# A change to a kernel

A Trainium2 kernel in Tile. Each change is traced through the code before it is run; then its result is given, and at the end why.

## The inputs

From the reference program:

~~~python
D_MODEL = 2048
BATCH = 1
SEQ = 256
DEPTH = 1
ATT_PATTERNS = ((128, 1), (512, 4), (2048, 16))
N_GROUPS_A = len(ATT_PATTERNS)
HEADS_PER_GROUP = 8
HEAD_DIM = 64
N_HEADS_A = N_GROUPS_A * HEADS_PER_GROUP
QKV_WIDTH_A = N_HEADS_A * HEAD_DIM
WIDTH_A = HEADS_PER_GROUP * HEAD_DIM
ATT_BLOCK = 128
N_REL_BUCKETS = 32
REL_MAX_DIST = 2048
NEG_INF = -1e30
CHUNK = 128
WIDTH_B = 768
N_GROUPS_B = 6
GROUP_B = WIDTH_B // N_GROUPS_B
WIDTH_C = 768
SSM_GROUP = 16
N_GROUPS_C = WIDTH_C // SSM_GROUP
SSM_STATE = 64
DT_MIN = 1e-3
DT_MAX = 1e-1
N_BRANCH = 3
D_FF = -(-8 * D_MODEL // (3 * 256)) * 256
ALPHA = (2 * DEPTH) ** 0.25
BETA = (8 * DEPTH) ** -0.25
IN_SPLIT = (QKV_WIDTH_A, QKV_WIDTH_A, QKV_WIDTH_A, 2 * WIDTH_B, WIDTH_C, N_BRANCH * D_MODEL)
IN_COLS = sum(IN_SPLIT)
kernel_name = 'hybrid_dilated_attn_gmlp_s5_deepnorm'
_first_inputs = setup_inputs
_narrow_inputs = setup_inputs
~~~

The reference program's inputs, by name, type and shape:

~~~text
x: float32 [1, 256, 2048]
w_in: float32 [1, 2048, 13056]
b_in: float32 [1, 13056]
rel_bias: float32 [32, 24]
sgu_ln_g: float32 [1, 768]
sgu_ln_b: float32 [1, 768]
w_s: float32 [1, 6, 128, 128]
b_s: float32 [1, 6, 128]
lam_re: float32 [1, 48, 64]
lam_im: float32 [1, 48, 64]
log_dt: float32 [1, 48]
b_re: float32 [1, 48, 64, 16]
b_im: float32 [1, 48, 64, 16]
c_re: float32 [1, 48, 16, 64]
c_im: float32 [1, 48, 16, 64]
d_skip: float32 [1, 768]
w_glu: float32 [1, 768, 768]
b_glu: float32 [1, 768]
w_pa: float32 [1, 512, 2048]
w_pb: float32 [1, 768, 2048]
w_pc: float32 [1, 768, 2048]
w_o: float32 [1, 2048, 2048]
ln1_g: float32 [1, 2048]
ln1_b: float32 [1, 2048]
w_ffn_in: float32 [1, 2048, 11264]
w_ffn_out: float32 [1, 5632, 2048]
ln2_g: float32 [1, 2048]
ln2_b: float32 [1, 2048]
~~~

## The kernel

This version passes the check below. Parts that the changes do not touch are left out, as marked.

~~~python
import math
from contextlib import ExitStack
import numpy as np
import concourse.bass as bass
import concourse.tile as tile
from concourse import mybir
from concourse._compat import with_exitstack
F32 = mybir.dt.float32
F32R = mybir.dt.float32r
I32 = mybir.dt.int32
AF = mybir.ActivationFunctionType
ALU = mybir.AluOpType
D = 2048
S = 256
H = 8
KD = D // 128
# ... lines 17 to 20 left out
L_TAB = 13 * 127
NJ = 24
C_UC, C_Q, C_K, C_G2, C_ZU, C_G01, C_GLU, C_DS = 0, 6, 18, 30, 46, 52, 84, 90
@with_exitstack
def hybrid_layer(ctx: ExitStack, tc: tile.TileContext, d: dict, out: bass.AP):
    nc = tc.nc
    const = ctx.enter_context(tc.tile_pool(name="const", bufs=1))
    sb = ctx.enter_context(tc.tile_pool(name="sb", bufs=1))
    psp = ctx.enter_context(tc.tile_pool(name="psp", bufs=1, space=bass.MemoryType.PSUM))
    dram = ctx.enter_context(tc.tile_pool(name="dram", bufs=1, space=bass.MemoryType.DRAM))
# ... lines 31 to 38 stand in the diff
        if n <= 256:
            t = sb.tile([128, 256], F32, tag="t1", bufs=6, name="tmp1")
        else:
            t = sb.tile([128, 512], F32, tag="t2", bufs=6, name="tmp2")
        return t[:, :n]
    def s6(shape, dt, name):
        return sb.tile(shape, dt, tag="s6", bufs=11, name=name)
    def copy_split(hi, lo, src, scale=1.0):
        A.activation(hi, src, AF.Copy, scale=scale)
        if scale == 1.0:
            V.tensor_tensor(lo, src, hi.bitcast(F32), op=ALU.subtract)
        else:
            V.scalar_tensor_tensor(lo, src, scale, hi.bitcast(F32), op0=ALU.mult, op1=ALU.subtract)
    class Unit:
        def __init__(self, src, k, n, mm, post=None, before=None, uses=1, home=None, fence=False,
                     role=None, pair=None):
            self.src, self.k, self.n = src, k, n
            self.role, self.pair = role, pair
            self.mm, self.post, self.before = mm, post, before
            self.uses, self.home, self.fence = uses, home, fence
    units = []
# ... lines 60 to 68 left out
    def wide(srcs, kk, act, post, before=None, st=None, only=None):
        st = {} if st is None else st
        total = kk * len(srcs)
        def mk(u):
            def mm(h, l):
                if u == 0:
                    st["ps"] = bank()
                wide_mm(st["ps"], h, l, act, u * kk, range(kk), total)
            return mm
        for u, src in enumerate(srcs):
            if only is None or u == only:
                last = u == len(srcs) - 1
                units.append(Unit(src, kk, 128, mk(u), (lambda: post(st["ps"])) if last else None,
                                  before if u == 0 else None))
# ... lines 83 to 93 left out
    def quad(items, act):
        sts = [{} for _ in items]
        held = []
        def mm(h, l):
            held.append((h, l))
            if len(held) == 4:
                for q in range(2):
                    for e in range(4):
                        if q == 0:
                            sts[e]["ps"] = bank()
                        wide_mm(sts[e]["ps"], *held[e], act, 0, range(4 * q, 4 * q + 4), 16)
        for i, (srcs, post) in enumerate(items):
            units.append(Unit(srcs[0], 8, 128, mm, uses=4 if i == 3 else 0, fence=True))
        for i, (srcs, post) in enumerate(items):
            wide(srcs, 8, act, post, st=sts[i], only=1)
    def quad_tiles(items, act, homes, hook):
        held = []
        def mm(h, l):
            held.append((h, l))
# ... lines 113 to 115 left out
            for t in range(2):
                for q, e in [(q, e) for q in range(2 + 2 * (1 - t)) for e in range(4)] + (
                        [(q, e) for e in range(4) for q in (2, 3)] if t else []):
                    hook(t, q, e)
                    if t == q == 0:
                        ps[e] = bank()
# ... lines 122 to 126 left out
        for half in range(2):
            for i, (srcs, post) in enumerate(items):
                units.append(Unit(srcs[half], 8, 128, mm, uses=0, home=None if half else homes[i], fence=True))
# ... lines 130 to 138 left out
    def tall(srcs, kk, n, act, post, before=None, late=None, homes=()):
        st = {}
        total = kk * len(srcs)
        first_held = len(srcs) - HL_BUFS - len(homes) if late else len(srcs)
        held = []
        def mk(u):
            def mm(h, l):
                if u == 0:
                    st["ps"] = [bank(), bank()]
                if u < first_held:
                    for t in range(2):
                        tall_mm(st["ps"][t], h, l, act, u * kk, kk, n, t, total)
                    return
                held.append((h, l))
                if u == len(srcs) - 1:
                    for t in range(2):
                        for i, (hh, ll) in enumerate(held):
                            tall_mm(st["ps"][t], hh, ll, act, (first_held + i) * kk, kk, n, t, total)
                            late(t, i)
                        post(st["ps"], t)
            return mm
        for u, src in enumerate(srcs):
            last = u == len(srcs) - 1
            units.append(Unit(src, kk, n, mk(u), (lambda: post(st["ps"])) if last and not late else None,
                              before if u == 0 else None,
# ... lines 164 to 166 left out
    def spawn(gen, rate=1, first=False):
        tasks.append((gen, rate, first))
        return gen
    def step_tasks(first):
        for it in list(tasks):
            for _ in range(it[1] if it[2] == first else 0):
                try:
                    next(it[0])
# ... lines 175 to 178 left out
    def later(fn, wait=1):
        deferred.append([fn, wait])
# ... lines 181 to 187 left out
    def finish(g):
        for it in list(tasks):
            if it[0] is g:
                for _ in g:
                    pass
                tasks.remove(it)
    with tc.manual_schedule():
        xT = sb.tile([128, KD, 512], F32R, tag="t32", bufs=1, name="xT")
        raws, hl, rest = {}, {}, {}
        def raw_tile():
            return sb.tile([128, 1024], F32, tag="raw", bufs=RAW_BUFS, name="raw")
        def load(n):
# ... lines 200 to 213 stand in the diff
            raws[n] = r
        def split_h(n):
            u = units[n]
            m = u.k * u.n
            if u.home:
                h, l = u.home()
# ... lines 220 to 252 stand in the diff
            while True:
                m = pos["h"]
                if m < pos["load"] and seq[m][1] < pos["n"] + 1 + ahead and (
                        units[seq[m][0]].home or pos["live"] < HL_BUFS):
                    split_h(seq[m][0])
                    pos["h"] += 1
                    pos["live"] += 0 if units[seq[m][0]].home else 1
                elif not top_up():
                    break
        def top_up():
# ... lines 263 to 272 stand in the diff
            return False
        def remainders(n=99):
            while pos["l"] < pos["h"] and n:
                n -= 1
                split_l(pos["seq"][pos["l"]][0])
                pos["l"] += 1
                top_up()
        s5 = {}
        bcol = const.tile([128, 96], F32, name="bcol")
        ident = const.tile([128, 128], F32, name="ident")
# ... lines 283 to 288 left out
        def add_bias(ps, col, dst, scale=1.0):
            t = tmp(256)
            A.activation(t, ps[:, 256:512], AF.Identity, bias=bcol[:, col:col + 1], scale=scale)
# ... lines 292 to 295 left out
        big = {}
        def post_uc(c):
            def post(ps):
                if c == 0:
                    big["uT"] = s6([128, 6, 256], F32, "uT")
                add_bias(ps, C_UC + c, big["uT"][:, c, :])
                if c == 5:
                    spawn(s5_block(0))
                    spawn(tables())
            return post
        def post_qk(nm, c, col, scale):
            def post(ps):
                if c % 6 == 0:
                    big[nm, c // 6] = s6([128, 6, 256], F32, f"{nm}{c // 6}")
                add_bias(ps, col + c, big[nm, c // 6][:, c % 6, :], scale)
            return post
        def load_row(nm, g, n):
            def before():
                big["row"] = tmp(n)
                nc.sync.dma_start(big["row"], d[nm][g * n:(g + 1) * n].partition_broadcast(128))
            return before
        def post_v(g):
            def post(ps):
                bv = big["row"]
                for t in range(2):
                    if g == 0:
                        big["v", t] = s6([128, 1536], F32, f"v{t}")
                    V.tensor_tensor(big["v", t][:, g * 512:(g + 1) * 512], ps[t], bv, op=ALU.add)
                if g == 2:
                    marks["att"] = spawn(attention(), first=True)
# ... lines 326 to 334 left out
        def post_zv(g):
            def post(ps):
                for t in range(2):
                    A.activation(z0v(t)[:, g * 384:(g + 1) * 384], ps[t][:, :384], AF.Copy)
                if g == 1:
                    finish(marks["att"])
                    marks["gmlp"] = spawn(gmlp())
            return post
        def s5_setup():
            P = s5["P"]
            PI = s5["i"]
            keep = const.tile([128, 3, NJ, 2], F32, name="s5keep")
            bm = s6([128, 2, NJ, 32], F32, "bm")
            bb = s6([128, 2, NJ, 32], F32, "bb")
            tmpb = s6([128, 2, NJ, 32], F32, "bbt")
# ... lines 350 to 352 left out
            lr, li, ldt = P[:, 0, :], P[:, 1, :], P[:, 2, :]
            def new():
                return P[:, free.pop(), :]
            pt = new()
            def ts(o, a, s1, s2, op0, op1=None):
                if op1 is None:
                    G.tensor_scalar(o, a, s1, None, op0=op0)
                else:
                    G.tensor_scalar(o, a, s1, s2, op0=op0, op1=op1)
            def tt(o, a, b, op):
                G.tensor_tensor(o, a, b, op=op)
            def stt(o, a, s, b, op0, op1):
                ts(pt, a, s, None, op0)
                tt(o, pt, b, op1)
            MAGIC = 12582912.0
            def exp(x):
# ... lines 369 to 371 left out
                ts(k, k, MAGIC, None, ALU.subtract)
# ... lines 373 to 375 left out
                for c in (1.0 / 120, 1.0 / 24, 1.0 / 6, 0.5, 1.0, 1.0):
                    tt(p, p, r, ALU.mult)
                    ts(p, p, c, None, ALU.add)
                ts(PI, k, 126.0, 8388608.0, ALU.add, ALU.mult)
                tt(p, p, PI.bitcast(F32), ALU.mult)
# ... lines 381 to 384 left out
            tt(th, li, dt, ALU.mult)
            ts(k, th, 1.0 / (2 * math.pi), MAGIC, ALU.mult, ALU.add)
            ts(k, k, MAGIC, None, ALU.subtract)
# ... lines 388 to 391 left out
            tt(q, r, r, ALU.mult)
            tt(x, lr, dt, ALU.mult)
            mag = exp(x)
            n2, t, cr, ci = new(), new(), new(), new()
            tt(n2, lr, lr, ALU.mult)
            tt(t, li, li, ALU.mult)
            tt(n2, n2, t, ALU.add)
            for _ in range(8):
                yield
# ... lines 401 to 408 left out
            for _ in range(4):
                yield
# ... lines 411 to 415 left out
            tt(ai, mag, sn, ALU.mult)
            ts(ai, ai, 2.0, None, ALU.mult)
            ts(m1, mag, 1.0, None, ALU.subtract)
            tt(ar1, mag, cm, ALU.mult)
            for ri in range(2):
                tt(keep[:, 0, :, ri], mag, ar1, ALU.add)
            tt(ar1, ar1, m1, ALU.add)
            ts(keep[:, 1, :, 0], ai, -1.0, None, ALU.mult)
            ts(keep[:, 1, :, 1], ai, 1.0, None, ALU.mult)
            tt(cr, ar1, lr, ALU.mult)
            tt(t, ai, li, ALU.mult)
            tt(cr, cr, t, ALU.add)
            tt(cr, cr, n2, ALU.mult)
            tt(ci, ai, lr, ALU.mult)
            tt(t, ar1, li, ALU.mult)
            tt(ci, ci, t, ALU.subtract)
            tt(ci, ci, n2, ALU.mult)
            s5["cm"] = s6([128, 2, NJ, 32], F32, "cm")
# ... lines 434 to 436 left out
            for p, m, op in ((0, 1, ALU.subtract), (1, 0, ALU.add)):
                G.tensor_tensor(bb[:, p], bm[:, p], crb, op=ALU.mult)
                G.tensor_tensor(tmpb[:, p], bm[:, m], cib, op=ALU.mult)
                G.tensor_tensor(bb[:, p], bb[:, p], tmpb[:, p], op=op)
            for _ in range(5):
                yield
            bbT = s6([128, 6, 2, 128], F32, "bbT")
            for c3 in range(3):
                ps = bank("sd")
# ... lines 446 to 450 left out
                A.activation(bbT[:, c3 * 2:c3 * 2 + 2].rearrange("p a b c -> p (a b c)"), ps, AF.Copy)
            s5["bbT"] = bbT
        def s5_block(b):
            if b == 0:
                while any(it[0] is marks["s5"] for it in tasks):
                    yield
                cm = s5["cm"]
                A.activation(cm[:, 1].rearrange("p j h -> p (j h)"), cm[:, 1].rearrange("p j h -> p (j h)"),
                             AF.Copy, scale=-1.0)
# ... lines 460 to 463 left out
            for cp in range(3):
                for j2 in range(2):
                    jjs = (2 * j2, 2 * j2 + 1)
                    pq = {jj: bank("sd") for jj in jjs}
# ... lines 468 to 476 left out
                    for jj in jjs:
                        A.activation(Xq[:, 2 * cp:2 * cp + 2, jj],
                                     pq[jj].rearrange("p (c r t) -> p c r t", c=2, r=2), AF.Copy)
                    yield
            t1 = sb.tile([128, NJ, 2], F32, tag="sc", bufs=2, name="t1")
            t2 = sb.tile([128, NJ, 2], F32, tag="sc", bufs=2, name="t2")
# ... lines 483 to 485 left out
            for t in range(128):
# ... lines 487 to 493 left out
                G.tensor_tensor(t1, keep[:, 0], prev, op=ALU.mult)
                G.tensor_tensor(t2, keep[:, 1], prev[:, :, ::-1], op=ALU.mult)
                G.tensor_tensor(cur, cur, t1, op=ALU.add)
                G.tensor_tensor(cur, cur, t2, op=ALU.add)
            if b == 0:
                G.tensor_copy(st, X[:, :, :, col(127)])
        def s5_out(b):
            uT, X, cm = big["uT"], s5["X"], s5["cm"]
            for c in range(6):
                ps = bank("sd")
# ... lines 504 to 511 left out
                yield
            if b == 0:
                spawn(s5_block(1))
            else:
                for c in range(6):
                    if c % 3 == 0:
                        big["yc", c // 3] = s6([128, 3, 512], F32R, f"yc{c // 3}")
                    y = big["yc", c // 3][:, c % 3, :]
                    if c == 0:
                        for i in range(2):
                            A.activation(uT[:, 3 * i:3 * i + 3, :], uT[:, 3 * i:3 * i + 3, :], AF.Gelu_apprx_tanh)
                        yield
                    copy_split(y[:, 0:256], y[:, 256:512], uT[:, c, :])
                    yield
# ... lines 526 to 529 left out
        def post_glu(c):
            def post(ps):
                if c % 3 == 0:
                    big["yc2", c // 3] = s6([128, 3, 512], F32R, f"yc2{c // 3}")
                if c == 0:
                    big["gs"] = s6([128, 6, 256], F32, "gs")
# ... lines 536 to 538 left out
                def rest():
                    V.scalar_tensor_tensor(s, s, 1.0, big["uT"][:, c, :], op0=ALU.add, op1=ALU.mult)
                    later(lambda: copy_split(y[:, 0:256], y[:, 256:512], s, 0.5), 0)
                def tanh():
                    A.activation(s, s, AF.Tanh, scale=0.5)
                    later(rest, 0)
                later(tanh)
            return post
        def tables():
# ... lines 548 to 550 left out
            tb = s6([8, 12, 127], F32, "tb")
            tb2 = tmp(127)[0:8]
            oh = s6([33, 1524], F32, "oh")
            nc.sync.dma_start(oh, d["oh"][:, 0:1524])
            oh2 = tmp(127)[0:33]
            nc.sync.dma_start(oh2, d["oh"][:, 1524:1651])
            for _ in range(5):
                yield
            for blk in range(4):
                ps = bank("sd")
# ... lines 561 to 576 left out
            for _ in range(4):
                yield
            for h2 in range(4):
                nc.sync.dma_start(s2[2 * h2:2 * h2 + 2].rearrange("h p l -> p h l"),
                                  s1[2 * h2:2 * h2 + 2].unsqueeze(0).to_broadcast([64, 2, L_TAB]))
                yield
            big["tab"] = s2
        def load_bias(h, t):
            bt = tmp()
# ... lines 586 to 594 left out
        def attention():
            order = [(hp, e) for hp in range(4) for e in range(2)]
            big["ya"] = [s6([128, 2, 512], F32R, f"ya{i}") for i in range(2)]
            nxt = [load_bias(0, t) for t in range(2)]
            yield
            pT = [[big["z0"][:, 12 + 2 * t:14 + 2 * t, :].rearrange("p a b -> p (a b)") for t in range(2)], None]
            def values(hp):
                ya = bank("sd")
# ... lines 603 to 612 left out
                copy_split(y[:, 0:256], y[:, 256:512], ya[:, 0:256])
            for n, (hp, e) in enumerate(order):
# ... lines 615 to 621 left out
                lg = [bank("sd"), bank("sd")]
# ... lines 623 to 632 left out
                yield
                pn = [tmp(256), tmp(256)]
                sm = [sb.tile([128, 4], F32, tag="sm", bufs=4, name="sm") for _ in range(2)]
                for t in range(2):
                    V.tensor_tensor_reduce(p[t], lg[t], p[t], -1.0, 3.0e38, ALU.add, ALU.min, sm[t][:, 0:1])
                    A.activation(p[t], p[t], AF.Exp, bias=sm[t][:, 0:1], scale=-1.0, accum_out=sm[t][:, 1:2])
# ... lines 639 to 644 left out
                yield
                pt = [bank("sd"), bank("sd")]
# ... lines 647 to 650 left out
                if e == 1:
                    pT[1] = [tmp(), tmp()]
                for t in range(2):
                    A.activation(pT[e][t], pt[t], AF.Copy)
                yield
            values(3)
        def gmlp():
            row = [tmp(384) for _ in range(2)]
            big["gm"] = s6([128, 2, 768], F32, "gm")
            mask = tmp()
# ... lines 661 to 663 left out
            for i, nm in enumerate(("sgu_g", "sgu_b")):
                nc.sync.dma_start(big["gm"][:, i, :], d[nm].partition_broadcast(128))
            nc.sync.dma_start(mask, d["mask"])
            def load_w(g):
                wms.append(tmp())
# ... lines 669 to 671 left out
            yield
            big["zu"] = s6([128, 6, 256], F32, "zu")
            zv = big["zv"] = s6([128, 2, 768], F32, "zv")
            for t in range(2):
# ... lines 676 to 678 left out
                yield
            for t in range(2):
                A.activation(zv[:, t, :], z0v(t), AF.Gelu_apprx_tanh)
# ... lines 682 to 684 left out
            for i in range(2):
                A.activation(big["zu"][:, 3 * i:3 * i + 3, :], big["z0"][:, 3 * i:3 * i + 3, :], AF.Gelu_apprx_tanh)
            yield
            for t in range(2):
# ... lines 689 to 691 left out
                yield
            rstd(mv[:, :, 1], rs, 2)
            yield
            for t in range(2):
                V.tensor_scalar(zv[:, t, :], zv[:, t, :], mv[:, t, 0:1], rs[:, t:t + 1],
                                op0=ALU.subtract, op1=ALU.mult)
                yield
            gm = big["gm"]
            for t in range(2):
                V.tensor_tensor(zv[:, t, :], zv[:, t, :], gm[:, 0, :], op=ALU.mult)
                yield
                V.tensor_tensor(zv[:, t, :], zv[:, t, :], gm[:, 1, :], op=ALU.add)
                yield
            bs = s6([128, 6, 256], F32, "bs")
# ... lines 706 to 710 left out
            for g in range(2):
                mask_w(g)
                yield
            for g in range(6):
# ... lines 715 to 717 left out
                ps = bank("sd")
# ... lines 719 to 721 left out
                yield
                if g % 3 == 0:
                    big["yb", g // 3] = s6([128, 3, 512], F32R, f"yb{g // 3}")
# ... lines 725 to 728 left out
                yield
                y = big["yb", g // 3][:, g % 3, :]
                copy_split(y[:, 0:256], y[:, 256:512], bs[:, g, :])
        eps = const.tile([128, 2], F32, name="eps")
        for i in range(2):
            G.memset(eps[:, i:i + 1], (EPS, 4 * EPS)[i])
        def rstd(var, out, n, i=0, fill=None):
            w = sb.tile([128, 4, 2], F32, tag="nw", bufs=2, name="nw")
            v, r, t, y = (w[:, i, :n] for i in range(4))
            A.activation(r, var, AF.Sqrt, bias=eps[:, i:i + 1])
# ... lines 739 to 753 left out
        def post_gate(f, b):
            def post(ps):
                if (f, b) == (0, 0):
                    big["gx"] = s6([128, 6, 256], F32, "gx")
                if b == 2 and f % 6 == 0:
                    big["g2", f // 6] = s6([128, 6, 256], F32, f"g2{f // 6}")
                s = gate(f, b)
                add_bias(ps, (C_G2 + f) if b == 2 else C_G01 + 2 * f + b, s)
                later(lambda: A.activation(s, s, AF.Tanh, scale=0.5))
# ... lines 763 to 769 left out
        def p_unit(f, b, before=None):
            k0, k1 = ((0, 4), (4, 10), (10, 16))[b]
            st = {}
            def mm(h, l):
                st["ps"] = o = bank()[:, 0:256]
# ... lines 775 to 780 left out
            def post():
                if (f, b) == (0, 0):
                    big["mab"] = sb.tile([128, 16, 256], F32, tag="t16", bufs=1, name="mab")
                if b == 2 and f % 3 == 0:
                    big["m", f // 3] = s6([128, 3, 512], F32R, f"m{f // 3}")
                g, m = gate(f, b), big["mab"][:, f, :]
                V.scalar_tensor_tensor(g if b else m, g, 1.0, st["ps"], op0=ALU.add, op1=ALU.mult)
                if b:
                    (G if b == 2 else V).tensor_tensor(m, m, g, op=ALU.add)
                if b == 2:
                    y = big["m", f // 3][:, f % 3, :]
                    later(lambda: copy_split(y[:, 0:256], y[:, 256:512], m))
            units.append(Unit(d["w_p"][f, :, k0:k1, :].rearrange("p k c -> p (k c)"), k1 - k0, 128, mm, post, before))
# ... lines 794 to 800 left out
        def load_res(g):
            def before():
# ... lines 803 to 806 left out
                big["x"] = [tmp(), tmp()]
                for t in range(2):
                    nc.sync.dma_start(big["x"][t], d["x_tok"][t * 128:(t + 1) * 128, g * 512:(g + 1) * 512])
            return before
        def post_o(g):
            def post(ps, t=None):
                for e in range(2) if t is None else [t]:
                    residual(g, ps[e], e, big["x"][e], zcols(e, g), 2 * ALPHA)
                if t is not None:
                    norm_stats(t, 1, lambda: ln1_norm(V, t, 0, 0))
                    ln1_norm(V, t, 0, 1)
                    for e, c in ((G, 1), (V, 2), (G, 3)) if t == 0 else ((G, 2),):
                        ln1_norm(e, t, c)
            return post
        def late_o(t, i):
# ... lines 822 to 825 left out
            if t and i > 2:
                split_h(pos["seq"][pos["h"]][0])
                pos["h"] += 1
                pos["live"] += 1
# ... lines 830 to 834 left out
        def norm(eng, t, z, wg, wb_, part=None):
            mv = big["mv", t]
            if eng is V:
                if part != 1:
                    big["u"] = tmp()[:, :z.shape[1]]
                    V.scalar_tensor_tensor(big["u"], z, mv[:, 0:1], wg, op0=ALU.subtract, op1=ALU.mult)
                if part != 0:
                    V.scalar_tensor_tensor(z, big["u"], mv[:, 2:3], wb_, op0=ALU.mult, op1=ALU.add)
            else:
                A.activation(z, z, AF.Identity, scale=mv[:, 2:3], bias=mv[:, 3:4])
                G.tensor_tensor(z, z, wg, op=ALU.mult)
                G.tensor_tensor(z, z, wb_, op=ALU.add)
        def ln1_load():
            big["ln1"] = [s6([128, 3, 512], F32, "ln1") for _ in range(3)]
            for i, nm in enumerate(("ln1_g", "ln1_b")):
# ... lines 850 to 856 left out
        def ln1_turn(t, c):
            ps = bank("sd")
# ... lines 859 to 861 left out
        def ln1_split(t, c):
            y = big["x1T"][:, c * 4:c * 4 + 4, :]
            copy_split(y[:, :, t * 128:(t + 1) * 128], y[:, :, 256 + t * 128:256 + (t + 1) * 128],
                       big["turn", t, c].rearrange("p (k t) -> p k t", k=4))
        def ln1_hook(t, q, e):
# ... lines 867 to 872 left out
            elif (t, q, e) == (0, 3, 0):
                turn(1, 0)
                ln1_norm(G, 1, 3)
                remainders(2)
            elif (t, q, e) == (1, 0, 2):
                turn(1, 1)
                remainders(1)
            elif (t, q, e) == (1, 1, 0):
                turn(1, 2)
                remainders()
            elif (t, q, e) == (1, 1, 3):
                turn(1, 3)
            elif (t, q) == (2, 0):
                pos["live"] -= 1
# ... lines 887 to 889 left out
        def home_x1(i):
            def home():
                if i == 0:
                    big["x1T"] = sb.tile([128, KD, 512], F32R, tag="t32", bufs=1, name="x1T")
                w = big["x1T"][:, 4 * i + 4:4 * i + 8, :].rearrange("p k t -> p (k t)")
# ... lines 895 to 908 left out
        def home_s6():
            return s6([128, 1024], F32R, "preh"), s6([128, 1024], F32R, "prel")
        def act_x1(k):
            return big["x1T"][:, k, :]
        def h_tile(f):
# ... lines 914 to 918 left out
            if ("h", i) not in big:
                big["h", i] = s6([128, 3, 512], F32R, f"h{i}")
# ... lines 921 to 923 left out
        def sum_halves(ps):
            s = tmp(256)
            A.activation(s, ps[:, 256:512], AF.Copy)
            V.tensor_tensor(s, ps[:, 0:256], s, op=ALU.add)
            return s
        def post_f1(f, up):
            def post(ps):
                s = sum_halves(ps)
                if not up:
                    w = tmp(256)
                    A.activation(w, s, AF.Tanh, scale=0.5)
                    V.scalar_tensor_tensor(w, w, 1.0, s, op0=ALU.add, op1=ALU.mult)
                    big["silu"] = w
                else:
                    w = big["silu"]
                    V.tensor_tensor(w, w, s, op=ALU.mult)
                    y = h_tile(f)
                    copy_split(y[:, 0:256], y[:, 256:512], w, 0.5)
            return post
        def first_sums():
            big["zd"] = dram.tile([128, 2, D], F32, name="zd")
            for t in range(2):
# ... lines 946 to 973 stand in the diff
        def act_s(s, i):
            a = big["S"][:, s, i, :]
            return a[:, 0:128], a[:, 128:256]
        def three(ps, a, h, l, start, stop):
            T.matmul(ps, lhsT=a[0], rhs=h, start=start, stop=False)
            T.matmul(ps, lhsT=a[1], rhs=h, start=False, stop=False)
# ... lines 980 to 1032 stand in the diff
                for n, m in ((6, 3), (5, 8)):
                    V.tensor_tensor(c[n], P[m], c[n], op=ALU.add)
                def rest(t):
# ... lines 1036 to 1067 stand in the diff
                    h_tile(f)
                    y = big["h0"][:, f:f + n] if f < 12 else big["h", (f - 12) // 3][:, f % 3:f % 3 + n]
# ... lines 1070 to 1077 stand in the diff
                    big["st"] = sb.tile([128, 2, 4, 6], F32, tag="lnst", bufs=1, name="lnst")
                for e in range(2) if t is None else [t]:
                    residual(g, ps[e], e, zcols(e, g), zcols(e, g), ALPHA)
                if t is not None:
                    norm_stats(t, 0, lambda: ln2_norm(V, t, 0, 512, 0))
                    ln2_norm(V, t, 0, 512, 1)
                    ln2_norm(V, t, 0, 512, 2)
                    if t == 0:
                        for e, c in ((G, 512), (V, 1024), (G, 1536)):
                            ln2_norm(e, t, c, 512)
                    else:
                        for c in (1536, 1792):
                            norm(G, t, big["z"][:, t, c:c + 256], *(big["ln2"][:, i, c:c + 256] for i in range(2)))
                        for e, c, n in ((V, 512, 512), (G, 1536, 256), (V, 1024, 512), (G, 1792, 256)):
                            ln2_norm(e, t, c, n, None if e is V else 2)
            return post
        def ln2_load():
            big["z"] = sb.tile([128, 2, D], F32, tag="t16", bufs=1, name="z")
# ... lines 1096 to 1101 stand in the diff
        def ln2_norm(eng, t, c, n, part=None):
            w, z = big["ln2"], big["z"][:, t, c:c + n]
            if part != 2:
                norm(eng, t, z, w[:, 0, c:c + n], w[:, 1, c:c + n], part)
            if part is None or part == 2:
                orows = out.rearrange("(i r) c -> r i c", r=4)
                for r in range(2):
                    nc.sync.dma_start(orows[2 * t + r, :, c:c + n], z[64 * r:64 * r + 64])
        quad([(wb(c), post_uc(c)) for c in range(4)], actx)
        for c in range(4, 6):
            wide(wb(c), 8, actx, post_uc(c))
        for c in range(12):
            wide(wb(6 + c), 8, actx, post_qk("q", c, C_Q, 0.125))
        for c in range(12):
            wide(wb(18 + c), 8, actx, post_qk("k", c, C_K, 1.0))
        for g in range(3):
            tall([d["w_v"][g, i].rearrange("p k c -> p (k c)") for i in range(8)], 2, 512, actx, post_v(g),
                 before=load_row("b_v", g, 512))
        for c in range(6):
            wide(wb(46 + c), 8, actx, post_zu(c), before=before_z if c == 0 else None)
        for g in range(2):
            tall([d["w_zv"][g, i].rearrange("p k c -> p (k c)") for i in range(8)], 2, 384, actx, post_zv(g))
        def gates(f, b):
            wide(wb(30 + f if b == 2 else 52 + 2 * f + b), 8, actx, post_gate(f, b))
        def glu(c):
            wide([d["w_glu"][c].rearrange("p k c -> p (k c)")], 6, act_yc, post_glu(c),
                 before=(lambda: finish(marks["y1"])) if c == 0 else None)
        marks["a"] = len(units)
# ... lines 1130 to 1139 left out
        marks["glu"] = len(units)
# ... lines 1141 to 1146 left out
        for g in range(4):
            if g == 0:
                marks["o"] = len(units)
            tall([d["w_o"][g, i].rearrange("p k c -> p (k c)") for i in range(8)], 2, 512, act_m, post_o(g),
                 before=load_res(g), late=late_o if g == 3 else None,
                 homes=[home_x1(i) for i in range(3)] if g == 3 else ())
        f1 = []
        marks["f1"] = len(units)
        for f in range(NF):
            for up in range(2):
                f1.append(([d["w_f1"][2 * f + up, :, u * 8:(u + 1) * 8, :].rearrange("p k c -> p (k c)")
                            for u in range(2)], post_f1(f, up)))
        quad_tiles(f1[:4], act_x1, [home_x24(i) for i in range(3)] + [home_s6], ln1_hook)
        for i, (srcs, post) in enumerate(f1):
            if 4 <= i < 8 * FIRST:
                wide(srcs, 8, act_x1, post, before=first_sums if i == 4 else None)
        for g in range(FIRST, LAST + 1):
# ... lines 1164 to 1170 stand in the diff
                 homes=[home_h(i) for i in range(3)] if g == 3 else ())
        Y0, Y1 = marks["a"] - 4, marks["glu"] - 7
        x_raw = sb.tile([128, KD, 256], F32, tag="t16", bufs=1, name="x_raw")
        def load_x(k0, k1):
            nc.sync.dma_start(x_raw[:, k0:k1, :], d["xT"][:, k0:k1, :])
        def split_x(k0, k1):
            y = xT[:, k0:k1, :]
            copy_split(y[:, :, 0:256], y[:, :, 256:512], x_raw[:, k0:k1, :])
        first_w = [[raw_tile()] + [sb.tile([128, 1024], F32R, tag=nm, bufs=HL_BUFS, name=nm) for nm in ("wh", "wl")]
                   for _ in range(4)]
        def load_w4(e, q):
            cs = slice(512 * q, 512 * q + 512)
            nc.sync.dma_start(first_w[e][0][:, cs], units[e].src[:, cs])
        def split_w4(e, q):
            r, h, l = (a[:, 512 * q:512 * q + 512] for a in first_w[e])
            copy_split(h, l, r)
            hl[e] = first_w[e][1:]
        s5["P"] = sb.tile([128, 40, NJ], F32, tag="x24", bufs=1, name="s5p")
        nc.gpsimd.dma_start(s5["P"][:, 0:3, :], d["s5p"])
# ... lines 1190 to 1201 left out
        G.tensor_scalar(bcol[:, C_Q:C_Q + 12], bcol[:, C_Q:C_Q + 12], 0.125, None, op0=ALU.mult)
# ... lines 1203 to 1205 left out
        for e in range(1, 4):
            split_w4(e, 0)
        split_x(4, 8)
        for e in range(4):
            split_w4(e, 1)
        split_x(8, 12)
        split_x(12, 16)
        seq = [(m, m) for m in range(len(units))]
        first = marks["f1"]
        seq = seq[:first] + seq[first + 4:]
# ... lines 1216 to 1222 stand in the diff
        for n, u in enumerate(units):
            pos["n"] = n
            if not u.fence:
                advance(AHEAD)
            if not u.fence and (n not in hl or n in raws or u.uses != 1):
                remainders()
            if u.before:
                u.before()
            u.mm(*hl.pop(n))
            pos["live"] -= u.uses
            if n == Y0:
                spawn(s5_out(0), 3)
            if n == Y1:
                marks["y1"] = spawn(s5_out(1), 2)
# ... lines 1237 to 1241 left out
            if not u.fence and not (n + 1 < len(units) and units[n + 1].fence):
                remainders()
_OUT = (S, D)
# ... lines 1245 to 1267 left out
def _lay_out(inp):
# ... lines 1269 to 1272 left out
    o["xT"] = x.T.reshape(KD, 128, S).transpose(1, 0, 2)
# ... lines 1274 to 1327 left out
def kernel(**inputs):
# ... lines 1329 to 1339 left out
    return r.results[0]["out_0_dram"].reshape(1, S, D)
~~~

## The check

Each version is built for the chip and then run in the instruction-level simulator with its race detector on. The run must end, and the outputs must be finite and agree with the reference within bounds. A version can fail by a data race, a semaphore race, a deadlock, NaN or inf, wrong values, a read of memory that it has not written, or a refusal by the build. The simulator fills memory that was never written with NaN and refuses most reads of bytes that still belong to an earlier tile. Tile gives a tile its slot at its first write; tiles of one tag take their slots in the order in which the code first writes them, while other ready work may be reordered; a deadlock over slots is found when the kernel is built.

## Change 1, to the kernel above

~~~diff
--- before.py
+++ after.py
@@ -31,8 +31,9 @@
     V, A, G, T = nc.vector, nc.scalar, nc.gpsimd, nc.tensor
     RAW_BUFS, HL_BUFS, AHEAD = 4, 4, 4
     PAD = 80
-    SP = 4
-    FIRST, LAST = 1, 9
+    PAIRS = (3, 4)
+    SP = len(PAIRS)
+    FIRST, LAST = 1, 10
     def bank(tag="mm"):
         return psp.tile([128, 512], F32, tag=tag, bufs=4, name=f"ps_{tag}")
     def tmp(n=512):
@@ -200,14 +201,9 @@
             u = units[n]
             if u.role in ("t1", "tt"):
                 return
-            if u.role == "g":
-                r = u.pair["g"] = s6([128, 1536], F32, "gt")
-                pos["g"] += 1
-            else:
-                r = raw_tile()
-                pos["raw"] += 1
-            if u.role == "u":
-                u.pair["u"] = r
+            r = raw_tile()
+            if u.role:
+                u.pair[u.role] = r
             dst = r[:, :u.k * u.n]
             nc.sync.dma_start(dst if len(u.src.shape) == 2 else dst.rearrange("p (f c) -> p f c", f=u.src.shape[1]),
                               u.src)
@@ -220,33 +216,32 @@
             else:
                 h = sb.tile([128, 1024], F32R, tag="wh", bufs=HL_BUFS, name="wh")
                 l = sb.tile([128, 1024], F32R, tag="wl", bufs=HL_BUFS, name="wl")
-            if u.role == "g":
+            if u.role == "g" and "t" not in u.pair:
                 combine(u.pair)
             elif u.role == "t1":
-                raws[n] = u.pair["g"][:, 1024:1536]
+                raws[n] = u.pair["t"][:, 0:512]
             elif u.role == "tt":
-                raws[n] = u.pair["t"]
+                raws[n] = u.pair["t"][:, 512:1536]
+                if u.pair["next"]:
+                    combine(u.pair["next"])
             A.activation(h[:, :m], raws[n][:, :m], AF.Copy)
             hl[n] = rest[n] = (h, l)
         def combine(p):
-            p["t"] = s6([128, 1024], F32, "tt")
+            p["t"] = s6([128, 1536], F32, "tt")
             b = [p[e][:, 0:1024].rearrange("p (f k c) -> p k f c", f=4, k=2) for e in "gu"]
             b11, b21, b12, b22 = b[0][:, 0], b[0][:, 1], b[1][:, 0], b[1][:, 1]
-            t1, t2, t4 = (a.rearrange("p (f c) -> p f c", f=4)
-                          for a in (p["g"][:, 1024:1536], p["t"][:, 0:512], p["t"][:, 512:1024]))
-            G.tensor_tensor(t1, b12, b11, op=ALU.subtract)
-            G.tensor_tensor(b12, b22, b12, op=ALU.subtract)
-            G.tensor_tensor(t2, b12, b11, op=ALU.add)
-            G.tensor_tensor(t4, b21, t2, op=ALU.subtract)
+            t1, t2, t4 = (p["t"][:, 512 * i:512 * i + 512].rearrange("p (f c) -> p f c", f=4) for i in range(3))
+            V.tensor_tensor(t1, b12, b11, op=ALU.subtract)
+            V.tensor_tensor(b12, b22, b12, op=ALU.subtract)
+            V.tensor_tensor(t2, b12, b11, op=ALU.add)
+            V.tensor_tensor(t4, b21, t2, op=ALU.subtract)
         def split_l(n):
             u = units[n]
             m = u.k * u.n
             h, l = rest.pop(n)
             V.tensor_tensor(l[:, :m], raws.pop(n)[:, :m], h[:, :m].bitcast(F32), op=ALU.subtract)
-            if u.role in (None, "u"):
+            if u.role not in ("t1", "tt"):
                 pos["raw"] -= 1
-            elif u.role == "tt":
-                pos["g"] -= 1
         pos = {}
         def advance(ahead):
             seq = pos["seq"]
@@ -263,10 +258,10 @@
             seq = pos["seq"]
             if pos["load"] < len(seq):
                 u = units[seq[pos["load"]][0]]
-                if u.role == "g" and pos["g"] >= u.pair["ahead"] or u.role in (None, "u") and pos["raw"] >= RAW_BUFS:
-                    return False
-                if u.role in ("t1", "tt") and pos["load"] - pos["l"] > 16:
-                    return False
+                if u.role not in ("t1", "tt"):
+                    if pos["raw"] >= RAW_BUFS:
+                        return False
+                    pos["raw"] += 1
                 load(seq[pos["load"]][0])
                 pos["load"] += 1
                 return True
@@ -946,28 +941,24 @@
                 nc.sync.dma_start(big["zd"][:, t, :], big["z"][:, t, :])
             spawn(sums())
         def sums():
-            srs = []
-            for j in range(SP // 2):
-                xr = s6([128, 4, 256], F32, "xr")
-                x = big["x1T"][:, 4 * j:4 * j + 4, :].bitcast(F32)
-                G.tensor_tensor(xr, x[:, :, 0:256], x[:, :, 256:512], op=ALU.add)
-                sr = s6([128, 4, 2, 128], F32, "sr")
-                a = xr.rearrange("p (i k) (t c) -> p k t i c", k=2, t=2)
-                a11, a21, a12, a22 = a[:, 0, 0], a[:, 0, 1], a[:, 1, 0], a[:, 1, 1]
-                G.tensor_tensor(sr[:, 0], a21, a22, op=ALU.add)
-                G.tensor_tensor(sr[:, 1], sr[:, 0], a11, op=ALU.subtract)
-                G.tensor_tensor(sr[:, 2], a11, a21, op=ALU.subtract)
-                G.tensor_tensor(sr[:, 3], a12, sr[:, 1], op=ALU.subtract)
-                srs.append(sr)
-            for _ in range(3):
-                yield
+            xr = s6([128, 4, 256], F32, "xr")
+            x = big["x1T"][:, 2 * PAIRS[0]:2 * PAIRS[0] + 4, :].bitcast(F32)
+            V.tensor_tensor(xr, x[:, :, 0:256], x[:, :, 256:512], op=ALU.add)
+            yield
+            sr = s6([128, 4, 2, 128], F32, "sr")
+            a = xr.rearrange("p (i k) (t c) -> p k t i c", k=2, t=2)
+            a11, a21, a12, a22 = a[:, 0, 0], a[:, 0, 1], a[:, 1, 0], a[:, 1, 1]
+            V.tensor_tensor(sr[:, 0], a21, a22, op=ALU.add)
+            V.tensor_tensor(sr[:, 1], sr[:, 0], a11, op=ALU.subtract)
+            V.tensor_tensor(sr[:, 2], a11, a21, op=ALU.subtract)
+            V.tensor_tensor(sr[:, 3], a12, sr[:, 1], op=ALU.subtract)
+            yield
             big["S"] = sb.tile([128, 4, SP, 256], F32R, tag="t16", bufs=1, name="S")
-            for j in range(SP // 2):
-                o = big["S"][:, :, 2 * j:2 * j + 2, :]
-                for s in range(4):
-                    copy_split(o[:, s, :, 0:128], o[:, s, :, 128:256], srs[j][:, s])
-                    if s % 2:
-                        yield
+            for s in range(4):
+                o = big["S"][:, s]
+                copy_split(o[:, :, 0:128], o[:, :, 128:256], sr[:, s])
+                if s % 2:
+                    yield
         def act2(t, k):
             a = big["x1T"][:, k, :]
             return a[:, t * 128:(t + 1) * 128], a[:, 256 + t * 128:256 + (t + 1) * 128]
@@ -980,53 +971,51 @@
             T.matmul(ps, lhsT=a[0], rhs=l, start=False, stop=stop)
         def seven(g):
             P = {}
+            tags = ("mm", "sd") if g % 2 == 0 else ("sd", "mm")
             def cols(w, j):
                 return w.rearrange("p (f k c) -> p k f c", f=4, k=2)[:, j]
-            def prod(n, a, h, l, i):
-                if i == 0 and n not in P:
-                    P[n] = bank("sd" if n in (1, 5, 6, 7) else "mm")
-                three(P[n], a, h, l, i == 0, n in (1, 5, 6, 7) and i == SP - 1)
+            def prod(n, a, h, l, start, stop):
+                if n not in P:
+                    P[n] = bank(tags[n in (1, 5, 6, 7)])
+                three(P[n], a, h, l, start, stop)
             def mk(role, i):
                 def mm(h, l):
+                    z = 2 * PAIRS[i]
+                    ends = i == 0, i == SP - 1
                     if role == "g":
-                        prod(1, act2(0, 2 * i), cols(h, 0), cols(l, 0), i)
-                        prod(2, act2(0, 2 * i + 1), cols(h, 1), cols(l, 1), i)
+                        prod(1, act2(0, z), cols(h, 0), cols(l, 0), *ends)
+                        prod(2, act2(0, z + 1), cols(h, 1), cols(l, 1), False, False)
                     elif role == "u":
-                        prod(7, act_s(2, i), cols(h, 0), cols(l, 0), i)
-                        prod(3, act_s(3, i), cols(h, 1), cols(l, 1), i)
+                        prod(7, act_s(2, i), cols(h, 0), cols(l, 0), *ends)
+                        prod(3, act_s(3, i), cols(h, 1), cols(l, 1), False, False)
                     elif role == "t1":
-                        prod(5, act_s(0, i), h[:, 0:512], l[:, 0:512], i)
+                        prod(5, act_s(0, i), h[:, 0:512], l[:, 0:512], *ends)
                     else:
-                        prod(6, act_s(1, i), h[:, 0:512], l[:, 0:512], i)
-                        prod(4, act2(1, 2 * i + 1), h[:, 512:1024], l[:, 512:1024], i)
+                        prod(6, act_s(1, i), h[:, 0:512], l[:, 0:512], *ends)
+                        prod(4, act2(1, z + 1), h[:, 512:1024], l[:, 512:1024], False, False)
                 return mm
             def mk8(up, i):
                 def mm(h, l):
                     for t in range(2):
-                        n = ((2, 4), (3, 8))[up][t]
-                        if n == 8 and i == SP:
-                            P[8] = bank("mm")
                         for j in range(2):
-                            three(P[n], act2(t, 2 * i + j), cols(h, j), cols(l, j),
-                                  n == 8 and (i, j) == (SP, 0), (i, j) == (7, 1))
+                            prod(((2, 4), (3, 8))[up][t], act2(t, 2 * i + j), cols(h, j), cols(l, j),
+                                 (i, j) == (0, 0), (i, j) == (7, 1))
                 return mm
             def begin():
                 if g > FIRST:
                     spawn(turns(g - 1))
             def evict():
-                c = P["c"] = {n: tmp() for n in (1, 7, 5, 6)}
-                for n in (1, 7, 5, 6):
-                    A.activation(c[n], P[n], AF.Copy)
-                G.tensor_tensor(c[6], c[1], c[6], op=ALU.add)
-                G.tensor_tensor(c[7], c[6], c[7], op=ALU.add)
-                G.tensor_tensor(c[6], c[6], c[5], op=ALU.add)
-                G.tensor_tensor(c[5], c[7], c[5], op=ALU.add)
+                c = P["c"] = {n: tmp() for n in (1, 7, 6, 5)}
+                A.activation(c[1], P[1], AF.Copy)
+                V.tensor_tensor(c[6], P[6], c[1], op=ALU.add)
+                V.tensor_tensor(c[7], P[7], c[6], op=ALU.add)
+                V.tensor_tensor(c[6], P[5], c[6], op=ALU.add)
+                V.tensor_tensor(c[5], P[5], c[7], op=ALU.add)
             def gates_():
                 c = P["c"]
-                for n, m in ((1, 2), (7, 4)):
+                P["w"] = [tmp(), tmp()]
+                for t, (n, m) in enumerate(((1, 2), (7, 4))):
                     V.tensor_tensor(c[n], P[m], c[n], op=ALU.add)
-                P["w"] = [tmp(), tmp()]
-                for t, n in enumerate((1, 7)):
                     A.activation(P["w"][t], c[n], AF.Tanh, scale=0.5)
             def ups():
                 c = P["c"]
@@ -1036,32 +1025,36 @@
                     w, a, b = P["w"][t], c[(1, 7)[t]], c[(6, 5)[t]]
                     V.scalar_tensor_tensor(w, w, 1.0, a, op0=ALU.add, op1=ALU.mult)
                     V.tensor_tensor(w, w, b, op=ALU.mult)
-                rest(0)
-                later(lambda: rest(1), 0)
+                    if t == 0:
+                        later(lambda: rest(1), 0)
+                later(lambda: rest(0), 0)
                 big["w", g] = P["w"]
             src = [d["w_f1"][8 * g + up:8 * g + 8:2].rearrange("f p k c -> p f k c") for up in range(2)]
+            pairs = [{} for _ in PAIRS]
+            for i, p in enumerate(pairs):
+                p["next"] = pairs[i + 1] if i + 1 < SP and g < LAST else None
             for i in range(8):
                 s = [a[:, :, 2 * i:2 * i + 2, :].rearrange("p f k c -> p f (k c)") for a in src]
-                if i < SP:
-                    pair = {"ahead": 3 if g < 9 else 2}
-                    units.append(Unit(s[0], 8, 128, mk("g", i), role="g", pair=pair,
+                if i in PAIRS:
+                    e = PAIRS.index(i)
+                    pair = pairs[e]
+                    units.append(Unit(s[0], 8, 128, mk("g", e), role="g", pair=pair))
+                    units.append(Unit(s[1], 8, 128, mk("u", e), role="u", pair=pair))
+                    units.append(Unit(None, 4, 128, mk("t1", e), role="t1", pair=pair))
+                    units.append(Unit(None, 8, 128, mk("tt", e), role="tt", pair=pair,
+                                      post=evict if e == SP - 1 else None))
+                else:
+                    units.append(Unit(s[0], 8, 128, mk8(0, i), post=gates_ if i == 7 else None,
                                       before=begin if i == 0 else None))
-                    units.append(Unit(s[1], 8, 128, mk("u", i), role="u", pair=pair))
-                    units.append(Unit(None, 4, 128, mk("t1", i), role="t1", pair=pair))
-                    units.append(Unit(None, 8, 128, mk("tt", i), role="tt", pair=pair,
-                                      post=evict if i == SP - 1 else None))
-                else:
-                    units.append(Unit(s[0], 8, 128, mk8(0, i), post=gates_ if i == 7 else None))
                     units.append(Unit(s[1], 8, 128, mk8(1, i), post=ups if i == 7 else None))
         def turns(g):
-            tag = "mm" if g < LAST else "sd"
-            for _ in range(6 if g < LAST else 2):
+            tag = "mm" if g % 2 == 0 and g < LAST else "sd"
+            for _ in range(3):
                 yield
             for t in range(2):
                 ps = bank(tag)
                 for f in range(4):
                     T.transpose(ps[:, f * 128:(f + 1) * 128], big["w", g][t][:, f * 128:(f + 1) * 128], ident)
-                yield
                 f = 4 * g
                 while f < 4 * g + 4:
                     n = min(4 * g + 4, 12 if f < 12 else f + 3 - f % 3) - f
@@ -1070,8 +1063,7 @@
                     copy_split(y[:, :, t * 128:(t + 1) * 128], y[:, :, 256 + t * 128:256 + (t + 1) * 128],
                                ps.rearrange("p (f c) -> p f c", f=4)[:, f - 4 * g:f - 4 * g + n], 0.5)
                     f += n
-                for _ in range(3 if g < LAST else 1):
-                    yield
+                yield
         def post_f2(g):
             def post(ps, t=None):
                 if (g, t) == (0, None):
@@ -1096,6 +1088,7 @@
             for t in range(2):
                 nc.sync.dma_start(big["z"][:, t, :], big["zd"][:, t, :])
             w = sb.tile([128, 2, D], F32, tag="t32", bufs=1, name="ln2w")
+            spawn(turns(LAST))
             for i, nm in enumerate(("ln2_g", "ln2_b")):
                 nc.sync.dma_start(w[:, i, :], d[nm].partition_broadcast(128))
             big["ln2"] = w
@@ -1164,7 +1157,7 @@
             seven(g)
         for i, (srcs, post) in enumerate(f1):
             if i >= 8 * LAST + 8:
-                wide(srcs, 8, act_x1, post, before=(lambda: spawn(turns(LAST))) if i == 8 * LAST + 8 else None)
+                wide(srcs, 8, act_x1, post)
         for g in range(4):
             tall([d["w_f2"][g, i].rearrange("p k c -> p (k c)") for i in range(22)], 2, 512, act_h, post_f2(g),
                  before=ln2_load if g == 0 else None, late=(lambda t, i: None) if g == 3 else None,
@@ -1216,7 +1209,7 @@
         for i in range(4):
             at = marks["o"] + 10 + 4 * i
             seq.insert(at + i, (first + i, at))
-        pos.update(load=4, h=4, l=4, live=4, raw=0, g=0, seq=seq)
+        pos.update(load=4, h=4, l=4, live=4, raw=0, seq=seq)
         while top_up():
             pass
         marks["s5"] = spawn(s5_setup())
~~~

### Trace

**Step 1, the hunks.**
- Constants: `PAIRS = (3, 4)`, `SP` 4 to 2, `LAST` 9 to 10.
- `load`: "g" moves from s6 to a `raw` slot; `pos["raw"]` is now counted in `top_up`.
- `split_h`/`combine`/`split_l`: the pair tile `t` is s6 `[128, 1536]` holding t1, t2, t4; the pair's combine may be issued at the previous pair's "tt"; GpSimd becomes VectorE.
- `top_up`: one raw limit; the guards on s6 and distance go.
- `sums`: one xr, one sr, `S` is `[128, 4, 2, 256]`.
- `seven`: bank tags swap by parity of g; start/stop flags are passed; `evict` reads PSUM on VectorE; `rest` is deferred twice.
- `turns`: tag by parity, 3 yields, one per t.
- `ln2_load` spawns `turns(LAST)`; the trailing `wide` loses its `before`; `pos` loses "g".

**Step 2, coverage of groups.** D_FF = 22·256 = 5632, so NF = 44 and f1 has 88 items. Groups 1 to 10 take items 8 to 87; `i >= 8 * LAST + 8` is i >= 88, so nothing remains there. `turns(10)` therefore needs a new home, and `ln2_load`, the `before` of the first f2 unit, gives it. Its h columns 40 to 43 are read only by f2 units 20 and 21 (kk = 2), while the turns finish by about unit 4.

**Step 3, are both raws present when `combine` runs?** `p[e] ... for e in "gu"` needs u loaded. Steady state: at unit n, units up to n+2 are split, and `raw` holds the next four source-bearing units. `advance` splits n+3, `live` becomes 4, and `top_up` runs until raw is 4. At g3 the four are g3, u3, g4, u4; t1 and tt load without a count. At tt3, g3 and u3 have been through `split_l`, so g4, u4 and the two units of i = 5 are in. Both keys exist at either call.

**Step 4, combine against split order.** `V.tensor_tensor(b12, b22, b12, ...)` overwrites u's raw with B22−B12. The u split follows in both paths: the g split precedes it, or tt3 precedes u4. `"t" not in u.pair` stops a second combine. b11 and b21 in g's raw are not written. Views: `[:, 0:512]` gives t1 (m = 512) and `[:, 512:1536]` gives t2, t4 (m = 1024), matching P6 on `h[:, 0:512]` and P4 on `h[:, 512:1024]`.

**Step 5, raw slots.** Each raw load counts +1 in `top_up` and −1 in `split_l` unless t1/tt. That is the lifetime of the tile: combine and both splits are issued before its count falls. Four slots serve four live tiles.

**Step 6, does s6 run short?** It has 11 slots of 6144 bytes; 1536·4 = 6144, so there is no growth. Index (43−12)//3 = 10 gives 11 h tiles in the end. At g = 9, `turns(8)` ends at f = 35, so h0 to h7 are held: 8 plus two `t` is 10. At g = 10, `turns(9)` covers f 36 to 39 and adds h8, h9: 10, leaving one slot. `p["next"]` is None where `g < LAST` fails, so each pair combines at its own g.

**Step 7, can that one slot deadlock VectorE?** Pair 4's combine writes `t` on VectorE and must wait for `split_l(tt3)`, also on VectorE. If split_h(g4) were issued first, the queue would block for ever. With `live` at 3 on entry, one split_h is issued per unit, and `if not u.fence and not (...): remainders()` issues its split_l before the next unit. Thus split_l(tt3) is ahead of combine(pair 4). h10 is first written in `turns(10)`, after the last `t` is read; 11 tiles fit.

**Step 8, PSUM banks.** Allocation for g = 1: P2, P4, P3, P8 on "sd"; P1, P7, P5, P6 on "mm". At g = 2 the tags swap: P2, P4, P3, P8 need four "mm", whose holders were read in `evict` at tt4 of g = 1. `turns(1)` (odd) takes two "sd", whose holders were read by `gates_` and `ups`. Three yields put its transposes at the fourth and fifth steps, before P1 at unit index 6. A middle group, g = 5: `turns(4)` takes "mm", P2 and its companions take "sd", P1 and its companions take "mm". At g = 10 the f2 banks take "mm" after gates and ups, and `turns(10)` uses "sd" by `g < LAST`, evicted at tt4. Nothing waits on a reader issued later.

**Step 9, accumulation.** P2, P4, P3, P8 start at `(i, j) == (0, 0)` and stop at (7, 1); the pair products add to P2, P3, P4 with False, False. P1, P7, P5, P6 start at e = 0 and stop at e = 1. Each tile is a full bank, so the Trainium skill's rule that `first_mm` clears the bits of the whole bank harms no neighbour.

**Step 10, algebra.** c6 = P6+P1; c7 = P7+c6; c6 += P5; c5 = P5+c7. Then P2, P4, P3, P8 are added. The quadrants are P1+P2, P1+P6+P7+P4, P1+P6+P5+P3 and P1+P6+P7+P5+P8. With t4 = B21−T2 the P4 sign is plus. This is Winograd's form, and P8 carries only the non-pair blocks. Each new VectorE add has one PSUM input, within the skill's limit of one PSUM tensor input.

**Step 11, S.** xr starts at k = 6, four blocks: i = 0 is blocks 6, 7 and i = 1 is 8, 9, which equal z = 2·3 and 2·4. `S[:, s]` is `[128, 2, 256]` against `sr[:, s]` `[128, 2, 128]`; shapes agree. `sums` yields four times, while the rest of group 0 plus i = 0 to 2 gives 14 units before P7 reads S. The t16 slot follows z, whose store to `zd` is issued first.

**Step 12, t2 tiles and deferral.** Six slots: four c, two w. Before `evict` of g, `turns(g-1)` has read w and `rest` has read c. rest(0) and then rest(1) are deferred with wait 0; the flush code is left out, but `tanh` already nests `later` that way. The first transpose comes on the fourth step, which leaves room for both.

**Step 13, end of x1T and S.** `ln2_load` reuses t32 and t16 after all g = 10 units are issued, so every old reader is already recorded. No printed line still reads `pos["g"]` or `pair["ahead"]`.

**Step 14, weighing.** No place led to a failure. The riskiest access is the pair-4 `t` of group 10 in the last s6 slot; the per-unit `remainders()` closes it. Remaining doubt lies in left-out flush lines and slot timing, with deadlock the likeliest alternative. The forecast is that the check will be passed.

Verdict before the run: it passes the check (chance of passing: 84 in 100).

### Result

The version passed the check. It also gave the right result on a Trainium2 chip.

## Why change 1 passed

A near version deadlocked:

~~~text
DeadlockException: Deadlock detected!
Tile tt_12898 (needed by I-12899, InstTensorTensor from kernel.py::234) is waiting for a slot of tag 's6' of pool 'sb' (bufs=11); all of that tag's slots are held by h0_10706, h1_10709, h2_11065, h3_11421, h4_11775, h5_11778, h6_12134, h7_12490, h8_12844, h9_12847, tt_12821.
Tile raw_12923 (needed by I-12924, InstDMACopy from kernel.py::208) is waiting for a slot of tag 'raw' (without tag= or offset=, a tile's tag is its name) of pool 'sb' (bufs=4); all of that tag's slots are held by raw_12799, raw_12817, raw_12851, raw_12878.
If the tiles on a line above must be live at the same time, raise bufs= for their tag or give some of them another tag.
[cut]
~~~

From that version to this one:

~~~diff
--- before.py
+++ after.py
@@ -1033,5 +1033,5 @@
             pairs = [{} for _ in PAIRS]
             for i, p in enumerate(pairs):
-                p["next"] = pairs[i + 1] if i + 1 < SP else None
+                p["next"] = pairs[i + 1] if i + 1 < SP and g < LAST else None
             for i in range(8):
                 s = [a[:, :, 2 * i:2 * i + 2, :].rearrange("p f k c -> p f (k c)") for a in src]
~~~

The tightest place is tag `s6` (bufs=11) in group 10. `turns(9)` has by then written h8 and h9, so h0 to h9 hold ten slots and one is left for `tt`.

With `and g < LAST`, `p["next"]` is None in group 10. Pair 4's `combine` then runs at its own `split_h`, through `if u.role == "g" and "t" not in u.pair`. The `remainders()` after each unit has issued `split_l` of pair 3's "tt" by then, so the last reader of the old `t` stands ahead on VectorE and frees the slot.

The near version lacked that term. There `split_h` of "tt" reached `combine(u.pair["next"])` before its own `A.activation` and `split_l` were issued. The new `t` needed a twelfth slot, and its first writer, I-12899 (InstTensorTensor), waited for tt_12821. The readers that would free tt_12821 come later in the code: a cycle. The message lists exactly h0 to h9 and tt_12821. The raw line, raw_12923, is likely a consequence.

In group 9 only h0 to h7 are held, so two `t` make ten and the early combine fits. The rule comes from the message and the code: under `manual_schedule`, a tile's slot must not depend on readers issued after the write that waits for it on the same engine.

The trace in hindsight. Steps 6 and 7 decided it: step 6 counts ten h tiles plus one `t` in group 10, and step 7 puts `split_l` of pair 3's "tt" ahead of pair 4's `combine`. The near version's message confirms the count. Steps 7 and 12 relied partly on left-out lines, step 12 openly: "the flush code is left out". The pass settles, for the simulator, the doubt of step 14 about slot timing and deferred work; the chip run separately gave the right result. The trace named no second fault.

To carry over. When a change prefetches the next tile of a tag before the current one's last readers are issued, count the slots held in the fullest iteration, here the last group, and check that a free one remains for the second tile.
